# A change to a kernel

A Trainium2 kernel in Tile. Each change is traced through the code before it is run; then its result is given, and at the end why.

## The inputs

From the reference program:

~~~python
D_MODEL = 2048
BATCH = 1
SEQ = 128
DEPTH = 1
DEC_BATCH = 1
DEC_SEQ = 512
PAST_LEN = 256
GRID_W = 64
HEAD_DIM = 128
ATTN_WIDTH = D_MODEL // 2
NA_HEADS = ATTN_WIDTH // HEAD_DIM
POOL_WIDTH = D_MODEL - ATTN_WIDTH
POOL_GROUPS = 4
POOL_GROUP_WIDTH = POOL_WIDTH // POOL_GROUPS
POOL_WINDOWS = (2, 4, 8, 16)
MIX_WIDTH = ATTN_WIDTH + POOL_WIDTH
IN_WIDTH = 3 * ATTN_WIDTH + POOL_WIDTH
WIN_R_MAX = 8
WIN_C = 16
STRIP_C = 2 * WIN_C
Q_BLOCK = 128
D_FF = ((8 * D_MODEL + 3 * 256 - 1) // (3 * 256)) * 256
EPS = 1e-6
NEG = -1e30
kernel_name = "hybrid_natten_poolmix_flow_step"
_drawn_inputs = setup_inputs
def setup_inputs(seed: int = 0) -> dict:
    key = jax.random.key(seed)
    ks = jax.random.split(key, 24)
    f32 = jnp.float32
    def nrm(k, shape, scale):
        return jax.random.normal(k, shape, f32) * scale
    def gain(k, shape):
        return 1.0 + 0.05 * jax.random.normal(k, shape, f32)
    return {
        "x_prompt": nrm(ks[0], (BATCH, SEQ, D_MODEL), 1.0),
        "x_sample": nrm(ks[1], (DEC_BATCH, DEC_SEQ, D_MODEL), 1.0),
        "cache_k": nrm(ks[2], (DEC_BATCH, DEPTH, PAST_LEN, NA_HEADS, HEAD_DIM), 1.0),
        "cache_v": nrm(ks[3], (DEC_BATCH, DEPTH, PAST_LEN, NA_HEADS, HEAD_DIM), 1.0),
        "c": nrm(ks[4], (DEC_BATCH, D_MODEL), 1.0),
        "c_ctx": nrm(ks[5], (D_MODEL,), 1.0),
        "w_ada": nrm(ks[6], (DEPTH, D_MODEL, 6 * D_MODEL), 0.5 * D_MODEL ** -0.5),
        "b_ada": nrm(ks[7], (DEPTH, 6 * D_MODEL), 0.02),
        "norm1_g": gain(ks[8], (DEPTH, D_MODEL)),
        "w_in": nrm(ks[9], (DEPTH, D_MODEL, IN_WIDTH), D_MODEL ** -0.5),
        "q_norm_g": gain(ks[10], (DEPTH, HEAD_DIM)),
        "k_norm_g": gain(ks[11], (DEPTH, HEAD_DIM)),
        "rpb": nrm(ks[12], (DEPTH, NA_HEADS, 2 * WIN_R_MAX - 1, 2 * WIN_C - 1), 0.1),
        "w_pool": nrm(ks[13], (DEPTH, POOL_GROUPS, POOL_GROUP_WIDTH, POOL_GROUP_WIDTH), POOL_GROUP_WIDTH ** -0.5),
        "pool_scale": gain(ks[14], (DEPTH, POOL_WIDTH)),
        "out_norm_attn_g": gain(ks[15], (DEPTH, ATTN_WIDTH)),
        "out_norm_pool_g": gain(ks[16], (DEPTH, POOL_WIDTH)),
        "w_out": nrm(ks[17], (DEPTH, MIX_WIDTH, D_MODEL), MIX_WIDTH ** -0.5),
        "norm2_g": gain(ks[18], (DEPTH, D_MODEL)),
        "w_gate": nrm(ks[19], (DEPTH, D_MODEL, D_FF), D_MODEL ** -0.5),
        "w_up": nrm(ks[20], (DEPTH, D_MODEL, D_FF), D_MODEL ** -0.5),
        "w_down": nrm(ks[21], (DEPTH, D_FF, D_MODEL), D_FF ** -0.5),
    }
def setup_inputs(seed=0):
    import zlib
    import numpy as np
    out = dict(_drawn_inputs(seed))
    spreads = {}
    factors = {'q_norm_g': 7.568,
     'rpb': 7.637,
     'pool_scale': 5.6,
     'out_norm_attn_g': 5.533,
     'out_norm_pool_g': 5.673,
     'norm2_g': 4.224}
    for name, (base, spread) in spreads.items():
        noise = np.random.default_rng([zlib.crc32(name.encode()), seed]).standard_normal(out[name].shape)
        drawn = base * np.exp(spread * noise) if base else spread * noise
        out[name] = __import__('jax').numpy.asarray(drawn.astype(out[name].dtype))
    for name, factor in factors.items():
        out[name] = (out[name] * factor).astype(out[name].dtype)
    return out
~~~

## The kernel

This version passes the check below. Parts that the changes do not touch are left out, as marked.

~~~python
from contextlib import ExitStack
import concourse.bass as bass
import concourse.tile as tile
from concourse import mybir
from concourse.masks import make_identity
from concourse._compat import with_exitstack
F32 = mybir.dt.float32
F32R = mybir.dt.float32r
BF16 = mybir.dt.bfloat16
AF = mybir.ActivationFunctionType
ALU = mybir.AluOpType
AX = mybir.AxisListType
PSUM = bass.MemoryType.PSUM
P = 128
D = 2048
NKT = D // P
NT = 5
TOK = NT * P
HB = TOK // 2
SMP = 512
HEADS = 8
DH = 128
AW = 1024
# ... lines 24 to 26 left out
GRID_W = 64
ROWS = 8
WIN_C = 16
# ... lines 30 to 36 stand in the diff
def tile_hybrid_step(
    ctx: ExitStack,
    tc: tile.TileContext,
# ... lines 40 to 59 left out
    y_sample: bass.AP,
    new_k: bass.AP,
    new_v: bass.AP,
# ... lines 63 to 68 stand in the diff
        if t == NT - 1:
            return dram_ap(prompt, c0, [[D, P], [1, cn]])
        return dram_ap(sample, t * 16 * D + c0, [[D, 16], [GRID_W * D, ROWS], [1, cn]])
    const = ctx.enter_context(tc.tile_pool(name="const", bufs=1))
    dram = ctx.enter_context(tc.tile_pool(name="dram", bufs=1, space=bass.MemoryType.DRAM))
# ... lines 74 to 77 left out
    wp_cm = tc.tile_pool(name="wp", bufs=1)
    wp = wp_cm.__enter__()
    def five(tag):
        return t5.tile([P, 512], F32, tag=("ta", "tb")[tag], name=("ta", "tb")[tag], bufs=5)
# ... lines 82 to 88 left out
    ident = const.tile([P, P], F32, name="ident")
    make_identity(nc, ident)
    ones = const.tile([P, P], F32, name="ones")
# ... lines 92 to 101 left out
    gqk = const.tile([P, 2], F32, name="gqk")
    nc.vector.tensor_scalar(gqk[:, 0:1], vec[:, V_QG : V_QG + 1], DH**-0.5, None, op0=ALU.mult)
    nc.vector.tensor_copy(gqk[:, 1:2], vec[:, V_KG : V_KG + 1])
    ssa = const.tile([P, NT, HEADS], F32, name="ssa")
# ... lines 106 to 109 left out
        hi = [hp.tile([P, TOK], F32R, tag=f"hi{k}", name=f"{which}hi{k}") for k in range(NKT)]
        lo = [hp.tile([P, TOK], F32R, tag=f"lo{k}", name=f"{which}lo{k}") for k in range(NKT)]
        return hi, lo
    def split(raw, lo_eng):
        hi = wp.tile([P, 512], F32R, tag="whi", name="whi", bufs=5)
        lo = wp.tile([P, 512], F32R, tag="wlo", name="wlo", bufs=5)
        nc.scalar.copy(hi, raw)
        lo_eng.tensor_tensor(lo, raw, hi.bitcast(F32), op=ALU.subtract)
        return hi, lo
    def load_raw():
        return wp.tile([P, 1024], F32, tag="raw", name="raw", bufs=3)
    def load_k(w, k0, nk, cols, raw=None):
        raw = load_raw() if raw is None else raw
        r3 = raw.rearrange("p (k n) -> p k n", k=nk)
        at = 0
        for c0, cn in cols:
            nc.sync.dma_start(
                r3[:, :, at : at + cn],
                w[k0 * P : (k0 + nk) * P, c0 : c0 + cn].rearrange("(k p) n -> p k n", p=P),
            )
            at += cn
        return raw
    def mm3(out, xhi, xlo, whi, wlo, first, last):
        mm(out, lhsT=xhi, rhs=whi, start=first, stop=False)
        mm(out, lhsT=xhi, rhs=wlo, start=False, stop=False)
        mm(out, lhsT=xlo, rhs=whi, start=False, stop=last)
# ... lines 136 to 141 left out
        lo_eng.tensor_tensor(lo, h, hi.bitcast(F32), op=ALU.subtract)
    def transpose_h(xn, c0, kt, psum, pool, which, hi, lo, lo_eng):
        ps_s = psum.tile([P, 512], F32, tag="tp", name="ps_s")
        ps_p = psum.tile([P, P], F32, tag="tq", name="ps_p")
        for t in range(4):
            nc.tensor.transpose(ps_s[:, t * P : (t + 1) * P], xn[t][:, c0 : c0 + P], ident)
        nc.tensor.transpose(ps_p, xn[4][:, c0 : c0 + P], ident)
        modulate(which, kt, hi, lo, ps_s, ps_p, pool, lo_eng)
    h_hi, h_lo = alloc_h("h")
    with (
        tc.tile_pool(name="start", bufs=1) as sp,
# ... lines 153 to 189 stand in the diff
                bsc = vec[:, V_BADA + sc_vec * NKT + k0 :][:, :n].unsqueeze(2).broadcast_to([P, n, 2])
                gain = vec[:, v_n + k0 :][:, :n].unsqueeze(2).broadcast_to([P, n, 2])
                dst = gs[which][:, k0 : k0 + n, :]
                nc.vector.tensor_tensor(dst, scale, bsc, op=ALU.add)
                nc.vector.scalar_tensor_tensor(dst, dst, 1.0, gain, op0=ALU.add, op1=ALU.mult)
# ... lines 195 to 201 stand in the diff
        for t in range(NT):
            xt = sp.tile([P, D], F32, tag=f"x{t}", name=f"x{t}")
            nc.sync.dma_start(xt, token_ap(x_sample, x_prompt, t, 0, D))
            junk = sp.tile([P, D], BF16, tag="junk", name="junk")
            nc.scalar.activation(junk, xt, AF.Square, accum_out=ss1[:, t : t + 1])
# ... lines 207 to 232 stand in the diff
                nc.scalar.dma_start(v_s[slot][:, vc], vacc[t][vb])
            nc.scalar.dma_start(new_v[:, vc], vacc[4][vb])
            for t, slot, h0 in ((0, 2, 64), (1, 3, 64), (2, 2, 0), (3, 3, 0)):
                nc.scalar.dma_start(v_s[slot, h0 : h0 + 64, vc], vacc[t][vb][h0 : h0 + 64, :])
    def run(gens):
        for g in gens:
            next(g, None)
    def drain(*gens):
        for g in gens:
            for _ in g:
                pass
    def gemm_in(cols, psum, bg):
        n = sum(cn for _, cn in cols)
        ps = [psum.tile([P, 512], F32, tag="g", name="g", bufs=NT)[:, :n] for _ in range(NT)]
        per = 1024 // n
        for k0 in range(0, NKT, per):
            raw = load_k(w_in, k0, per, cols)
            for i in range(2):
                whi, wlo = split(raw[:, i * 512 : i * 512 + 512], nc.gpsimd)
                for j in range(per // 2):
                    kt = k0 + i * per // 2 + j
                    wc = slice(j * n, j * n + n)
                    for t in range(NT):
                        tk = slice(t * P, (t + 1) * P)
                        mm3(ps[t], h_hi[kt][:, tk], h_lo[kt][:, tk], whi[:, wc], wlo[:, wc], kt == 0, kt == NKT - 1)
                    for g, steps in bg:
                        run([g] * steps)
        return ps
    def to_sbuf(ps):
# ... lines 262 to 272 stand in the diff
            for i in range(2):
                for s in range(2):
                    part, cs = raw[:, i * 512 : i * 512 + 512], c4[:, k0 + i, s : s + 1]
                    if k0 + i == 0:
                        nc.vector.tensor_scalar(acc[:, s, :], part, cs, None, op0=ALU.mult)
                    else:
# ... lines 279 to 287 stand in the diff
            for s in range(2):
                tr = psum.tile([P, 512], F32, tag="o", name="tr")
                for q in range(4):
                    nc.tensor.transpose(tr[:, q * P : (q + 1) * P], acc[:, s, q * P : (q + 1) * P], ident)
                nc.vector.tensor_reduce(
                    red[:, :, s], tr.rearrange("p (c k) -> p c k", c=4), axis=AX.X, op=ALU.add
                )
            if kind == 2:
                bg = vec[:, V_BADA + 5 * NKT + 4 * n :][:, :4].unsqueeze(2).broadcast_to([P, 4, 2])
                nc.vector.tensor_tensor(g2c[:, 4 * n : 4 * n + 4, :], red, bg, op=ALU.add)
            elif kind == 1:
                finish_mod(which, 4 * n, 4, red, None, 3, 4)
            else:
                finish_mod(which, 4 * n, 4, None, red, 3, 4)
# ... lines 302 to 312 stand in the diff
        for g in gens:
            yield from g
    def attention(pair, ev, ap, psum):
        kn_out = new_k.rearrange("p (h d) -> p h d", d=DH)
# ... lines 317 to 330 stand in the diff
            if t == 4:
# ... lines 332 to 368 stand in the diff
            nc.sync.dma_start(vt[:, 0:7, :], v_s[:, :, hc].rearrange("c p d -> p c d"))
            nc.sync.dma_start(vt[:, 7:9, :], cache_v[:, hc].rearrange("(c p) d -> p c d", p=P))
            rt = ap.tile([P, RW], F32, tag="rt", name="rt", bufs=1)
            first = RPB_PAD + head * RPB_H + 7 * 31 + 15 - 16 + RW - 1
            nc.sync.dma_start(rt, dram_ap(rpb, rpb.shape[0] - 1 - first, [[1, 16], [31, 8], [1, RW]]))
            bm = ap.tile([P, 4, 256], F32, tag="bm", name="bm", bufs=1)
# ... lines 375 to 381 left out
            ):
                cols = sn // 8
                src = rt[:, RW - 1 - r0 :]
                src = bass.AP(tensor=src.tensor, offset=src.offset, ap=[list(src.ap[0]), [-1, cols], [-31, 8]])
                nc.gpsimd.tensor_tensor(
                    bm[:, cb, s0 : s0 + sn].rearrange("p (c r) -> p c r", r=8),
                    src,
# ... lines 389 to 438 stand in the diff
    at_cm = tc.tile_pool(name="att", bufs=1)
    ap = at_cm.__enter__()
    cmask = ap.tile([P, 4, 256], F32, name="cmask")
    nc.sync.dma_start(cmask, col_mask)
    kgb = ap.tile([P, DH], F32, name="kgb")
    nc.sync.dma_start(kgb, dram_ap(k_norm_g, 0, [[0, P], [1, DH]]))
    ad_cm = tc.tile_pool(name="ada", bufs=1)
    ad = ad_cm.__enter__()
    units = (
        [lambda p, n=n: ada_rows(2, 0, n, psum, p) for n in range(4)]
        + [lambda p, n=n: ada_cols(2, 1, n, psum, p) for n in range(4)]
# ... lines 450 to 463 stand in the diff
    po = po_cm.__enter__()
    z = [po.tile([P, TOK], F32, name=f"z{e}") for e in range(8)]
    sqs = po.tile([P, TOK], F32, name="sqs")
    rsp = const.tile([P, NT], F32, name="rsp")
    rsa = const.tile([P, NT], F32, name="rsa")
    def split_u(ps):
        n = ps[0].shape[-1]
        out = []
# ... lines 472 to 479 stand in the diff
        for gl in range(u[0][0].shape[-1] // 256):
            g = g0 + gl
# ... lines 482 to 493 left out
            for ct in range(2):
# ... lines 495 to 500 left out
                mm(dp, lhsT=u[4][0][:, cs], rhs=bp, start=True, stop=False)
                mm(dp, lhsT=u[4][1][:, cs], rhs=bp, start=False, stop=True)
                d = po.tile([P, TOK], F32, tag="dT", name="dT", bufs=4)
                nc.vector.tensor_tensor(d[:, 0:SMP], ds, rc[:, 0:SMP], op=ALU.mult)
# ... lines 505 to 510 stand in the diff
                yp = psum.tile([P, P], F32, tag="o", name="yp")
                for ct in range(2):
                    w_ = wpl[:, ct, et * P : et * P + P]
                    mm(ys, lhsT=w_, rhs=dT[ct][:, 0:SMP], start=ct == 0, stop=ct == 1)
# ... lines 515 to 517 left out
                scale = vec[:, V_PS + e : V_PS + e + 1]
                nc.scalar.activation(z[e][:, 0:SMP], ys, AF.Copy, scale=scale)
                nc.scalar.activation(z[e][:, SMP:TOK], yp, AF.Copy, scale=scale)
                if e == 0:
                    nc.gpsimd.tensor_tensor(sqs, z[e], z[e], op=ALU.mult)
                else:
                    sq = po.tile([P, TOK], F32, tag="sq", name="sq", bufs=1)
# ... lines 525 to 530 stand in the diff
        m_lo[kt] = hp.tile([P, TOK], F32R, tag=f"lo{kt}", name=f"mlo{kt}")
        return m_hi[kt], m_lo[kt]
    def attn_merge():
        ss = po.tile([P, NT], F32, name="ssm")
        nc.vector.tensor_reduce(ss, ssa, axis=AX.X, op=ALU.add)
        rstd(rsa, ss, NT, AW)
        yield
        for kt in range(8):
            am = po.tile([P, TOK], F32, tag="am", name="am", bufs=2)
            nc.sync.dma_start(am, a_s[kt])
            hi, lo = merged(kt)
# ... lines 542 to 544 left out
    def pool_merge(e0, e1):
        for e in range(e0, e1):
            gain = vec[:, V_OP + e : V_OP + e + 1]
            hi, lo = merged(8 + e)
# ... lines 549 to 551 left out
    def pool_stats():
        ps = psum.tile([P, NT, 2], F32, tag="o", name="pst")
        for t in range(NT):
            mm(ps[:, t, :], lhsT=sqs[:, t * P : (t + 1) * P], rhs=ones[:, 0:2], start=True, stop=True)
        ss = po.tile([P, NT], F32, name="ssp")
# ... lines 557 to 561 left out
    u_ps = gemm_in([(3 * AW + 512, 256)], psum, [(pool0, 1)])
    drain(pool0)
    pool1 = pooling(2, split_u(u_ps))
    u_ps = gemm_in([(3 * AW + 768, 256)], psum, [(pool1, 1)])
    drain(pool1)
    drain(attn_merge())
    pool2 = chain(pooling(3, split_u(u_ps)), pool_merge(6, 8), pool_stats())
    drain(pool_merge(0, 6))
    def gemm_out(n, k_from, bg):
        ps = [psum.tile([P, 512], F32, tag="g", name="g", bufs=NT) for _ in range(NT)]
        for k0 in range(k_from, k_from + 8, 2):
            raw = load_k(w_out, k0, 2, [(n * 512, 512)])
            for i in range(2):
                kt = k0 + i
                whi, wlo = split(raw[:, i * 512 : i * 512 + 512], nc.gpsimd)
                for t in range(NT):
                    tk = slice(t * P, (t + 1) * P)
# ... lines 579 to 587 left out
    ps = gemm_out(1, 0, [(pool2, 1)])
    drain(pool2)
    po_cm.__exit__(None, None, None)
    op_cm = tc.tile_pool(name="outp", bufs=1)
# ... lines 592 to 598 stand in the diff
        bb = pool.tile([P, 512], F32, tag="gbias", name="gbias", bufs=1)
        nc.sync.dma_start(bb, dram_ap(b_ada, v * D + n * 512, [[0, P], [1, 512]]))
        for s in range(2):
# ... lines 602 to 615 stand in the diff
                tiles = [op.tile([P, 512], F32, tag="xo", name="xo", bufs=NT) for _ in range(NT)]
            else:
                tiles = [five(n // 2) for _ in range(NT)]
# ... lines 619 to 627 stand in the diff
            nc.sync.dma_start(x2_s[t][:, n * 512 : n * 512 + 512], x2[n][t])
    drain(ada2)
    rs2 = const.tile([P, NT], F32, name="rs2")
    nc.vector.tensor_reduce(rs2, ss2, axis=AX.X, op=ALU.add)
# ... lines 632 to 638 left out
    fin = ctx.enter_context(tc.tile_pool(name="fin", bufs=1, reuse_waits="tile"))
    hop_cm = tc.tile_pool(name="hop", bufs=1, reuse_waits="tile")
# ... lines 641 to 655 stand in the diff
        f = pool.tile([P, 8, P], F32, tag="wf", name="wf", bufs=wf_bufs)
        nc.sync.dma_start(f[:, 4:8, :].rearrange("p s n -> p (s n)").rearrange("p (k n) -> p k n", k=2), src)
        tt = lambda o, a, b, op: nc.gpsimd.tensor_tensor(f[:, o, :], f[:, a, :], f[:, b, :], op=op)
        tt(0, 7, 5, ALU.add)
# ... lines 660 to 662 left out
        hi = pool.tile([P, 7, P], F32R, tag="xhi", name="xhi", bufs=bufs)
        lo = pool.tile([P, 7, P], F32R, tag="xlo", name="xlo", bufs=bufs)
# ... lines 665 to 670 left out
        for b, (xs, ys) in zip(ps, PRODUCTS):
# ... lines 672 to 674 left out
    def combine(ps, c):
        p1, p6, p5, p7, p3, p4, p2 = ps
        add = lambda o, a, b: nc.vector.tensor_tensor(o, a, b, op=ALU.add)
# ... lines 678 to 686 left out
    h_op = [
        (hop.tile([P, 7, HB], F32R, name=f"hop_hi{k}"), hop.tile([P, 7, HB], F32R, name=f"hop_lo{k}"))
        for k in range(8)
    ]
    def norm2(k, xa, xb, tag, bufs):
        c0 = (k % 4) * P
        f = full_f()
        pr = psum.tile([P, 512], F32, tag=tag, name="n2p", bufs=bufs)
        for j, xn in ((0, xa), (1, xb)):
            kt = k + 8 * j
# ... lines 697 to 708 left out
        for j, xn in ((0, xa), (1, xb)):
            kt = k + 8 * j
            d = f[:, 4 + 2 * j : 6 + 2 * j, :].rearrange("p s n -> p (s n)")
            nc.tensor.transpose(pr[:, j * P : (j + 1) * P], xn[4][:, c0 : c0 + P], ident)
            nc.vector.tensor_scalar(
                d[:, SMP:TOK],
                pr[:, j * P : (j + 1) * P],
                gs[2][:, kt, 1:2],
                sh[2][:, kt, 1:2],
# ... lines 718 to 727 stand in the diff
            src = w.rearrange("(h k p) n -> p k h n", h=2, p=P)[:, k, :, pair * 256 : pair * 256 + 256]
            products(ps, x_operands(src, *where), h_op[k], k == 0, k == 7)
            yield
# ... lines 731 to 734 left out
    for n, tag in ((1, 0), (3, 1)):
        tiles = [five(tag) for _ in range(NT)]
        for t in range(NT):
            nc.sync.dma_start(tiles[t], x2_s[t][:, n * 512 : n * 512 + 512])
# ... lines 739 to 744 stand in the diff
    drain(gate)
    tw_cm.__exit__(None, None, None)
    t5_cm.__exit__(None, None, None)
    gu = ctx.enter_context(tc.tile_pool(name="gu", bufs=1, side="right", reuse_waits="tile"))
    def four():
        return [gu.tile([P, HB], F32, tag="c", name="c", bufs=8) for _ in range(4)]
    for pair in range(NPAIR):
        if pair:
            ps = banks()
            drain(gate_or_up(w_gate, pair, ps, gu, 3, 3))
# ... lines 755 to 758 left out
        ps = banks()
        drain(gate_or_up(w_up, pair, ps, gu, 3, 3))
        c = four()
        combine(ps, c)
        for q in range(4):
            nc.vector.tensor_tensor(c[q], c[q], sg[q], op=ALU.mult)
# ... lines 765 to 776 stand in the diff
            for i in range(2):
                d = acc[j][:, 2 * i : 2 * i + 2, :].rearrange("p s n -> p (s n)")
                kt = 2 * j + i
                for s, sl in ((0, slice(0, SMP)), (1, slice(SMP, TOK))):
                    nc.scalar.activation(d[:, sl], d[:, sl], AF.Copy, scale=g2c[:, kt, s : s + 1])
        for t in range(NT):
            xt = dp.tile([P, 512], F32, tag="xt", name="xt", bufs=4)
            nc.sync.dma_start(xt, x2_s[t][:, j2 * 512 : j2 * 512 + 512])
            tr = psum.tile([P, 512], F32, tag="x", name="ytr", bufs=1)
            for q in range(4):
                j, i = 2 * j2 + q // 2, q % 2
                d = acc[j][:, 2 * i : 2 * i + 2, :].rearrange("p s n -> p (s n)")
                nc.tensor.transpose(tr[:, q * P : (q + 1) * P], d[:, t * P : (t + 1) * P], ident)
            nc.vector.tensor_tensor(xt, tr, xt, op=ALU.add)
# ... lines 791 to 803 stand in the diff
            else:
                c = four()
                combine(ps, c)
# ... lines 807 to 814 stand in the diff
    t = np.arange(SMP)
    order = np.array([r * GRID_W + cb * 16 + jj for cb in range(4) for jj in range(16) for r in range(ROWS)])
    mask = np.full((P, 4, 256), -1e30, np.float32)
    for cb in range(4):
        half = lambda tl, h: [tl * 16 + h * 8 + j for j in range(8)]
# ... lines 820 to 822 left out
        for jj in range(16):
            st = min(max(cb * 16 + jj - WIN_C // 2, 0), GRID_W - WIN_C)
            mask[jj * 8 : jj * 8 + 8, cb, (cols >= st) & (cols < st + WIN_C)] = 0.0
    rc = np.zeros((4, TOK), np.float32)
    def band(n, w):
        i = np.arange(n)
        lo, hi = np.clip(i - w // 2, 0, n), np.clip(i + w // 2, 0, n)
# ... lines 830 to 841 left out
def kernel(**inputs):
# ... lines 843 to 849 left out
        axis=1,
# ... lines 851 to 876 left out
    for name, a in given:
        a = np.ascontiguousarray(a)
        arrays[f"in_{name}_dram"] = a
        args.append(nc.dram_tensor(f"in_{name}_dram", a.shape, mybir.dt.from_np(a.dtype), kind="ExternalInput").ap())
    flat = [(P, D), (SMP, D), (P, AW), (P, AW)]
    for k, (shape, dtype) in enumerate(_OUTS):
        args.append(nc.dram_tensor(f"out_{k}_dram", flat[k], mybir.dt.from_np(np.dtype(dtype)), kind="ExternalOutput").ap())
# ... lines 884 to 887 left out
~~~

## The check

Each version is built for the chip and then run in the instruction-level simulator with its race detector on. The run must end, and the outputs must be finite and agree with the reference within bounds. A version can fail by a data race, a semaphore race, a deadlock, NaN or inf, wrong values, a read of memory that it has not written, or a refusal by the build. The simulator fills memory that was never written with NaN and refuses most reads of bytes that still belong to an earlier tile. Tile gives a tile its slot at its first write; tiles of one tag take their slots in the order in which the code first writes them, while other ready work may be reordered; a deadlock over slots is found when the kernel is built.

## Change 1, to the kernel above

~~~diff
--- before.py
+++ after.py
@@ -30,7 +30,7 @@
 POOL_WINDOWS = (2, 4, 8, 16)
 RPB_H = 15 * 31
 RPB_PAD = 16
-ADA_SPLIT = 9
+ADA_SPLIT = 10
 RW = 265
 V_BADA, V_C, V_CC, V_N1, V_N2, V_OA, V_OP, V_PS, V_QG, V_KG, V_COUNT = 0, 96, 112, 128, 144, 160, 168, 176, 184, 185, 186
 @with_exitstack
@@ -63,6 +63,7 @@
 ):
     nc = tc.nc
     mm = nc.tensor.matmul
+    ctx.enter_context(tc.manual_schedule(engines={mybir.EngineType.PE}))
     def dram_ap(ap, offset, pattern):
         return bass.AP(tensor=ap.tensor, offset=ap.offset + offset, ap=pattern)
     def token_ap(sample, prompt, t, c0, cn):
@@ -153,37 +154,42 @@
         tc.tile_pool(name="start_ps", bufs=1, space=PSUM) as pp,
     ):
         vacc = [[five(vb) for vb in range(2)] for _ in range(NT)]
-        def ada_start(b):
-            k0 = 2 * b
+        def ada_start(k0, n):
+            m = n * P
             acc = pp.tile([P, 512], F32, tag="ada", name="acc", bufs=1)
             for kk in range(NKT // 2):
-                raw = sp.tile([P, 2, 512], F32, tag="araw", name="araw", bufs=4)
+                raw = sp.tile([P, 2, 2 * m], F32, tag="araw", name="araw", bufs=4)
                 for half, c0 in ((0, D + k0 * P), (1, k0 * P)):
                     nc.sync.dma_start(
-                        raw[:, :, half * 256 : half * 256 + 256],
-                        w_ada[2 * kk * P : 2 * (kk + 1) * P, c0 : c0 + 256].rearrange("(k p) n -> p k n", p=P),
+                        raw[:, :, half * m : half * m + m],
+                        w_ada[2 * kk * P : 2 * (kk + 1) * P, c0 : c0 + m].rearrange("(k p) n -> p k n", p=P),
                     )
                 for i in range(2):
                     kt = 2 * kk + i
                     j = kt % 4
                     mm(
-                        acc[32 * j : 32 * j + 32, :],
+                        acc[32 * j : 32 * j + 32, 0 : 2 * m],
                         lhsT=c4[:, kt, :],
                         rhs=raw[:, i, :],
                         start=kt < 4,
                         stop=kt >= NKT - 4,
                         tile_position=(0, 32 * j),
                     )
+                yield
             au = sp.tile([P, 512], F32, tag="au", name="au", bufs=2)
-            nc.scalar.copy(au, acc)
+            nc.scalar.copy(au[:, 0 : 2 * m], acc[:, 0 : 2 * m])
+            yield
             tr = pp.tile([P, 512], F32, tag="ada", name="tr", bufs=1)
-            for q in range(4):
+            for q in range(2 * n):
                 nc.tensor.transpose(tr[:, q * P : (q + 1) * P], au[:, q * P : (q + 1) * P], ident)
             red = sp.tile([P, 4, 2], F32, tag="red", name="red", bufs=2)
             nc.vector.tensor_reduce(
-                red, tr.rearrange("p (c j s) -> p c s j", c=4, j=4)[:, :, 0:2, :], axis=AX.X, op=ALU.add
+                red[:, 0 : 2 * n, :],
+                tr[:, 0 : 2 * m].rearrange("p (c j s) -> p c s j", c=2 * n, j=4)[:, :, 0:2, :],
+                axis=AX.X,
+                op=ALU.add,
             )
-            finish_mod(1, k0, 2, red[:, 0:2, :], red[:, 2:4, :], 0, 1)
+            finish_mod(1, k0, n, red[:, 0:n, :], red[:, n : 2 * n, :], 0, 1)
         def finish_mod(which, k0, n, scale, shift, sh_vec, sc_vec):
             v_n = V_N1 if which == 1 else V_N2
             if scale is not None:
@@ -195,7 +201,7 @@
             if shift is not None:
                 bsh = vec[:, V_BADA + sh_vec * NKT + k0 :][:, :n].unsqueeze(2).broadcast_to([P, n, 2])
                 nc.vector.tensor_tensor(sh[which][:, k0 : k0 + n, :], shift, bsh, op=ALU.add)
-        ada_start(0)
+        blocks = [(0, 1), (1, 1)] + [(k, 2) for k in range(2, NKT, 2)]
         xn = []
         ss1 = sp.tile([P, NT], F32, name="ss1")
         rs1 = sp.tile([P, NT], F32, name="rs1")
@@ -207,26 +213,35 @@
             rstd(rs1[:, t : t + 1], ss1[:, t : t + 1], 1, D)
             nc.vector.tensor_scalar(xt, xt, rs1[:, t : t + 1], None, op0=ALU.mult)
             xn.append(xt)
-        ada_start(1)
-        for b in range(NKT // 2):
-            for kt in (2 * b, 2 * b + 1):
-                transpose_h(xn, kt * P, kt, pp, sp, 1, h_hi[kt], h_lo[kt], nc.vector)
-            if b + 2 < NKT // 2:
-                ada_start(b + 2)
+        def turn(kt):
+            transpose_h(xn, kt * P, kt, pp, sp, 1, h_hi[kt], h_lo[kt], nc.gpsimd)
+        for _ in ada_start(*blocks[0]):
+            pass
+        turn(0)
+        for b, (k0, n) in enumerate(blocks):
+            more = b + 1 < len(blocks)
+            ahead = ada_start(*blocks[b + 1]) if more else iter(())
+            group = 0
             for vb in range(2):
-                raw = load_k(w_in, 2 * b, 2, [(2 * AW + vb * 512, 512)])
-                ws = [split(raw[:, i * 512 : i * 512 + 512], nc.gpsimd) for i in range(2)]
+                raw = load_k(w_in, k0, n, [(2 * AW + vb * 512, 512)], load_raw()[:, 0 : n * 512])
+                ws = [split(raw[:, i * 512 : i * 512 + 512], nc.gpsimd) for i in range(n)]
                 for t in range(NT):
                     tk = slice(t * P, (t + 1) * P)
                     ps = pp.tile([P, 512], F32, tag="g", name="g", bufs=4)
-                    for i in range(2):
-                        kt = 2 * b + i
-                        mm3(ps, h_hi[kt][:, tk], h_lo[kt][:, tk], *ws[i], i == 0, i == 1)
+                    for i in range(n):
+                        kt = k0 + i
+                        mm3(ps, h_hi[kt][:, tk], h_lo[kt][:, tk], *ws[i], i == 0, i == n - 1)
                     dst = vacc[t][vb]
                     if b == 0:
                         nc.scalar.copy(dst, ps)
                     else:
                         nc.vector.tensor_tensor(dst, ps, dst, op=ALU.add)
+                    for _ in range((2, 2, 2, 3, 0, 1, 0, 0, 0, 0)[group]):
+                        next(ahead, None)
+                    if more and group >= 8:
+                        for kt in range(*{(8, 1): (0, 1), (9, 1): (1, 1), (8, 2): (0, 1), (9, 2): (1, 2)}[group, blocks[b + 1][1]]):
+                            turn(blocks[b + 1][0] + kt)
+                    group += 1
         for vb in range(2):
             vc = slice(vb * 512, vb * 512 + 512)
             for t, slot in enumerate((0, 1, 4, 5, 6)):
@@ -262,11 +277,12 @@
         out = []
         for t in range(NT):
             ev = five(0)
-            nc.scalar.copy(ev, ps[t])
+            with tc.high_priority():
+                nc.scalar.copy(ev, ps[t])
             out.append(ev)
         return out
     def ada_unit(col0, psum, pool, done):
-        acc = pool.tile([P, 2, 512], F32, tag="aacc", name="aacc", bufs=1)
+        acc = pool.tile([P, 2, 512], F32, tag="aacc", name="aacc", bufs=2)
         for k0 in range(0, NKT, 2):
             raw = pool.tile([P, 1024], F32, tag="araw", name="araw", bufs=2)
             load_k(w_ada, k0, 2, [(col0, 512)], raw)
@@ -279,9 +295,23 @@
                         nc.vector.scalar_tensor_tensor(
                             acc[:, s, :], part, cs, acc[:, s, :], op0=ALU.mult, op1=ALU.add
                         )
-            if k0 == NKT - 2:
-                done(acc)
             yield
+        yield lambda: done(acc)
+    def ada_chain(units):
+        due = []
+        for unit in units:
+            for step in unit:
+                if callable(step):
+                    due.append([3, step])
+                    continue
+                yield
+                due = [[n - 1, f] for n, f in due]
+                while due and due[0][0] <= 0:
+                    due.pop(0)[1]()
+        for _ in range(3):
+            yield
+        for _, f in due:
+            f()
     def ada_cols(which, kind, n, psum, pool):
         def done(acc):
             red = pool.tile([P, 4, 2], F32, tag="red2", name="red2", bufs=1)
@@ -302,11 +332,19 @@
         return ada_unit((3 + kind) * D + n * 512, psum, pool, done)
     def ada_rows(v, slot, n, psum, pool):
         def done(acc):
+            ps = psum.tile([P, 512], F32, tag="o", name="gr")
             for s in range(2):
-                ps = psum.tile([P, 512], F32, tag="o", name="gr")
-                mm(ps, lhsT=ones, rhs=acc[:, s, :], start=True, stop=True)
-                row = pool.tile([1, 512], F32, tag="grow", name="grow", bufs=1)
-                nc.scalar.copy(row, ps[0:1, :])
+                mm(
+                    ps[32 * s : 32 * s + 32, :],
+                    lhsT=ones[:, 0:32],
+                    rhs=acc[:, s, :],
+                    start=True,
+                    stop=True,
+                    tile_position=(0, 32 * s),
+                )
+            for s in range(2):
+                row = acc[32 * s : 32 * s + 1, s, :]
+                nc.scalar.copy(row, ps[32 * s : 32 * s + 1, :])
                 nc.sync.dma_start(g_s[slot + s : slot + s + 1, n * 512 : n * 512 + 512], row)
         return ada_unit(v * D + n * 512, psum, pool, done)
     def chain(*gens):
@@ -317,14 +355,14 @@
         qT = [ap.tile([P, TOK], F32, tag=f"qT{i}", name=f"qT{i}", bufs=2) for i in range(2)]
         kT = [ap.tile([P, 7, P], F32, tag=f"kT{i}", name=f"kT{i}", bufs=2) for i in range(2)]
         ckT = ap.tile([P, 2, 256], F32, tag="ckT", name="ckT", bufs=1)
-        ck = ap.tile([P, 2, 2, DH], F32, tag="ck", name="ck", bufs=1)
+        ck = five(1).rearrange("p (c h d) -> p c h d", c=2, h=2)
         nc.sync.dma_start(ck, cache_k[:, 2 * pair * DH : (2 * pair + 2) * DH].rearrange("(c p) (h d) -> p c h d", p=P, d=DH))
-        for t in range(NT):
+        for n, t in enumerate((4, 0, 1, 2, 3)):
             e3 = ev[t].rearrange("p (c d) -> p c d", d=DH)
-            sq = five(1).rearrange("p (c d) -> p c d", d=DH)
-            nc.gpsimd.tensor_tensor(sq, e3, e3, op=ALU.mult)
+            sq = five(1)
+            nc.scalar.activation(sq, ev[t], AF.Square)
             ss = ap.tile([P, 4], F32, tag="ss", name="ss", bufs=2)
-            nc.vector.tensor_reduce(ss, sq, axis=AX.X, op=ALU.add)
+            nc.vector.tensor_reduce(ss, sq.rearrange("p (c d) -> p c d", d=DH), axis=AX.X, op=ALU.add)
             rs = ap.tile([P, 4], F32, tag="rs", name="rs", bufs=2)
             rstd(rs, ss, 4, DH)
             nc.vector.tensor_tensor(e3, e3, rs.unsqueeze(2).broadcast_to([P, 4, DH]), op=ALU.mult)
@@ -332,37 +370,39 @@
                 kn = ap.tile([P, 2, DH], F32, tag="kn", name="kn", bufs=1)
                 nc.vector.tensor_tensor(kn, e3[:, 2:4, :], kgb.unsqueeze(1).broadcast_to([P, 2, DH]), op=ALU.mult)
                 nc.sync.dma_start(kn_out[:, 2 * pair : 2 * pair + 2, :], kn)
-            yield
-        tr = psum.tile([P, 512], F32, tag="tp", name="tr")
-        for i in range(2):
-            for c in range(2):
-                nc.tensor.transpose(tr[:, (2 * i + c) * P : (2 * i + c + 1) * P], ck[:, c, i, :], ident)
-        nc.scalar.copy(ckT.rearrange("p h n -> p (h n)"), tr)
-        tr = psum.tile([P, 512], F32, tag="tp", name="tr")
-        for c in range(4):
-            nc.tensor.transpose(tr[:, c * P : (c + 1) * P], ev[4][:, c * DH : (c + 1) * DH], ident)
-        for i in range(2):
-            nc.vector.tensor_scalar(qT[i][:, SMP:TOK], tr[:, i * P : (i + 1) * P], gqk[:, 0:1], None, op0=ALU.mult)
-            nc.vector.tensor_scalar(kT[i][:, 6, :], tr[:, (2 + i) * P : (3 + i) * P], gqk[:, 1:2], None, op0=ALU.mult)
+            if n == 1:
+                yield
+        vts, bms, ats = [], [], []
         yield
-        for i in range(2):
+        kg = gqk[:, 1:2]
+        def prompt_and_cache():
+            tr = psum.tile([P, 512], F32, tag="tp", name="tr")
+            for i in range(2):
+                for c in range(2):
+                    nc.tensor.transpose(tr[:, (2 * i + c) * P : (2 * i + c + 1) * P], ck[:, c, i, :], ident)
+            nc.scalar.copy(ckT.rearrange("p h n -> p (h n)"), tr)
+            tr = psum.tile([P, 512], F32, tag="o", name="tr")
+            for c in range(4):
+                nc.tensor.transpose(tr[:, c * P : (c + 1) * P], ev[4][:, c * DH : (c + 1) * DH], ident)
+            for i in range(2):
+                nc.scalar.activation(qT[i][:, SMP:TOK], tr[:, i * P : (i + 1) * P], AF.Copy, scale=gqk[:, 0:1])
+                nc.scalar.activation(kT[i][:, 6, :], tr[:, (2 + i) * P : (3 + i) * P], AF.Copy, scale=kg)
+        def turn_qk(i, k_tag):
             tr = psum.tile([P, 512], F32, tag="tp", name="tr")
             for t in range(4):
                 nc.tensor.transpose(tr[:, t * P : (t + 1) * P], ev[t][:, i * DH : (i + 1) * DH], ident)
             nc.scalar.activation(qT[i][:, 0:SMP], tr, AF.Copy, scale=gqk[:, 0:1])
-            yield
-            tr = psum.tile([P, 512], F32, tag="tp", name="tr")
+            tr = psum.tile([P, 512], F32, tag=k_tag, name="tr")
             for t in range(4):
                 nc.tensor.transpose(tr[:, t * P : (t + 1) * P], ev[t][:, (2 + i) * DH : (3 + i) * DH], ident)
-            kg = gqk[:, 1:2]
-            nc.vector.tensor_scalar(kT[i][:, 0:2, :], tr[:, 0:256].rearrange("p (t k) -> p t k", t=2), kg, None, op0=ALU.mult)
-            nc.vector.tensor_scalar(kT[i][:, 4:6, :], tr[:, 256:512].rearrange("p (t k) -> p t k", t=2), kg, None, op0=ALU.mult)
+            t2 = tr.rearrange("p (h t k) -> p h t k", h=2, t=2)
+            nc.vector.tensor_scalar(kT[i][:, 0:2, :], t2[:, 0], kg, None, op0=ALU.mult)
+            nc.scalar.activation(kT[i][:, 4:6, :], t2[:, 1], AF.Copy, scale=kg)
             t4 = tr.rearrange("p (t h k) -> p t h k", t=4, h=2)
             m4 = kT[i][:, 2:4, :].rearrange("p t (h k) -> p t h k", h=2)
             nc.vector.tensor_scalar(m4[:, :, 0, :], t4[:, 2:4, 0, :], kg, None, op0=ALU.mult)
-            nc.vector.tensor_scalar(m4[:, :, 1, :], t4[:, 0:2, 1, :], kg, None, op0=ALU.mult)
-            yield
-        for i in range(2):
+            nc.scalar.activation(m4[:, :, 1, :], t4[:, 0:2, 1, :], AF.Copy, scale=kg)
+        def load_head(i):
             head = 2 * pair + i
             hc = slice(head * DH, (head + 1) * DH)
             vt = ap.tile([P, 9, DH], F32, tag="vt", name="vt", bufs=2)
@@ -389,50 +429,84 @@
                     cmask[:, cb, s0 : s0 + sn].rearrange("p (c r) -> p c r", r=8),
                     op=ALU.add,
                 )
-            at = ap.tile([P, NT, DH], F32, tag="at", name="at", bufs=1)
-            yield
-            for t in range(NT):
-                tk = slice(t * P, (t + 1) * P)
-                if t < 4:
-                    s0 = (0, 1, 3, 4)[t]
-                    n, chunks = 512, (s0, s0 + 1, 7, 8)
-                    sps = psum.tile([P, 512], F32, tag="s", name="sps")
-                    mm(sps[:, 0:256], lhsT=qT[i][:, tk], rhs=kT[i][:, s0 : s0 + 2, :], start=True, stop=True)
-                    mm(sps[:, 256:512], lhsT=qT[i][:, tk], rhs=ckT[:, i, :], start=True, stop=True)
-                    nc.vector.tensor_tensor(sps[:, 0:256], sps[:, 0:256], bm[:, t, :], op=ALU.add)
-                else:
-                    n, chunks = 128, (6,)
-                    sps = psum.tile([P, 512], F32, tag="s", name="sps")
-                    mm(sps[:, 0:128], lhsT=qT[i][:, tk], rhs=kT[i][:, 6, :], start=True, stop=True)
-                st = ap.tile([P, 4], F32, tag="st", name="st", bufs=2)
-                nc.vector.tensor_reduce(st[:, 0:1], sps[:, :n], axis=AX.X, op=ALU.max, negate=True)
-                pr = five(1)
-                nc.scalar.activation(pr[:, :n], sps[:, :n], AF.Exp, bias=st[:, 0:1], accum_out=st[:, 1:2])
-                nc.vector.reciprocal(st[:, 2:3], st[:, 1:2])
-                yield
-                tr = psum.tile([P, 512], F32, tag="tp", name="tr")
-                for c in range(n // P):
-                    nc.tensor.transpose(tr[:, c * P : (c + 1) * P], pr[:, c * P : (c + 1) * P], ident)
-                pt = five(1)
-                nc.scalar.copy(pt[:, :n], tr[:, :n])
-                ops = psum.tile([P, P], F32, tag="o", name="ops")
-                for c, slot in enumerate(chunks):
-                    mm(ops, lhsT=pt[:, c * P : (c + 1) * P], rhs=vt[:, slot, :], start=c == 0, stop=c == len(chunks) - 1)
-                nc.vector.tensor_scalar(at[:, t, :], ops, st[:, 2:3], None, op0=ALU.mult)
-                yield
+            vts.append(vt)
+            bms.append(bm)
+            ats.append(ap.tile([P, NT, DH], F32, tag="at", name="at", bufs=1))
+        units = [(i, t) for i in range(2) for t in range(NT)]
+        stat, prob, chunk = {}, {}, {}
+        def scores(u):
+            i, t = units[u]
+            tk = slice(t * P, (t + 1) * P)
+            sps = psum.tile([P, 512], F32, tag="s", name="sps")
+            if t < 4:
+                s0 = (0, 1, 3, 4)[t]
+                n, chunk[u] = 512, (s0, s0 + 1, 7, 8)
+                mm(sps[:, 0:256], lhsT=qT[i][:, tk], rhs=kT[i][:, s0 : s0 + 2, :], start=True, stop=True)
+                mm(sps[:, 256:512], lhsT=qT[i][:, tk], rhs=ckT[:, i, :], start=True, stop=True)
+                nc.vector.tensor_tensor(sps[:, 0:256], sps[:, 0:256], bms[i][:, t, :], op=ALU.add)
+            else:
+                n, chunk[u] = 128, (6,)
+                mm(sps[:, 0:128], lhsT=qT[i][:, tk], rhs=kT[i][:, 6, :], start=True, stop=True)
+            st = ap.tile([P, 4], F32, tag="st", name="st", bufs=4)
+            nc.vector.tensor_reduce(st[:, 0:1], sps[:, :n], axis=AX.X, op=ALU.max, negate=True)
+            pr = five(1)
+            nc.scalar.activation(pr[:, :n], sps[:, :n], AF.Exp, bias=st[:, 0:1], accum_out=st[:, 1:2])
+            nc.vector.reciprocal(st[:, 2:3], st[:, 1:2])
+            stat[u], prob[u] = st, pr
+        def turn_p(u):
+            n = len(chunk[u])
+            tr = psum.tile([P, 512], F32, tag="tp", name="tr")
+            for c in range(n):
+                nc.tensor.transpose(tr[:, c * P : (c + 1) * P], prob[u][:, c * P : (c + 1) * P], ident)
+            pt = five(1)
+            nc.scalar.copy(pt[:, : n * P], tr[:, : n * P])
+            prob[u] = pt
+        def values(u):
+            i, t = units[u]
+            ops = psum.tile([P, P], F32, tag="o", name="ops")
+            for c, slot in enumerate(chunk[u]):
+                mm(
+                    ops,
+                    lhsT=prob[u][:, c * P : (c + 1) * P],
+                    rhs=vts[i][:, slot, :],
+                    start=c == 0,
+                    stop=c == len(chunk[u]) - 1,
+                )
+            nc.vector.tensor_scalar(ats[i][:, t, :], ops, stat[u][:, 2:3], None, op0=ALU.mult)
+            if t == 4:
+                sq = ap.tile([P, NT, DH], F32, tag="sqa", name="sqa", bufs=1)
+                nc.gpsimd.tensor_tensor(sq, ats[i], ats[i], op=ALU.mult)
+                nc.vector.tensor_reduce(ssa[:, :, 2 * pair + i], sq, axis=AX.X, op=ALU.add)
+        def turn_out(i):
+            head = 2 * pair + i
             gain = vec[:, V_OA + head : V_OA + head + 1]
             aT = ap.tile([P, TOK], F32, tag="aT", name="aT", bufs=1)
             tr = psum.tile([P, 512], F32, tag="tp", name="tr")
             for t in range(4):
-                nc.tensor.transpose(tr[:, t * P : (t + 1) * P], at[:, t, :], ident)
+                nc.tensor.transpose(tr[:, t * P : (t + 1) * P], ats[i][:, t, :], ident)
             nc.scalar.activation(aT[:, 0:SMP], tr, AF.Copy, scale=gain)
             tr = psum.tile([P, P], F32, tag="o", name="trp")
-            nc.tensor.transpose(tr, at[:, 4, :], ident)
+            nc.tensor.transpose(tr, ats[i][:, 4, :], ident)
             nc.vector.tensor_scalar(aT[:, SMP:TOK], tr, gain, None, op0=ALU.mult)
             nc.sync.dma_start(a_s[head], aT)
-            sq = ap.tile([P, NT, DH], F32, tag="sqa", name="sqa", bufs=1)
-            nc.gpsimd.tensor_tensor(sq, at, at, op=ALU.mult)
-            nc.vector.tensor_reduce(ssa[:, :, head], sq, axis=AX.X, op=ALU.add)
+        prompt_and_cache()
+        yield
+        turn_qk(0, "s")
+        load_head(0)
+        yield
+        for step in range(14):
+            if step == 0:
+                turn_qk(1, "o")
+            if step == 4:
+                load_head(1)
+            if 0 <= step - 2 < 10:
+                values(step - 2)
+            if 0 <= step - 1 < 10:
+                turn_p(step - 1)
+            if step < 10:
+                scores(step)
+            if step in (8, 13):
+                turn_out(step // 13)
             yield
     ps_cm = tc.tile_pool(name="in_ps", bufs=1, space=PSUM)
     psum = ps_cm.__enter__()
@@ -450,14 +524,16 @@
         + [lambda p, n=n: ada_cols(2, 0, n, psum, p) for n in range(4)]
         + [lambda p, n=n: ada_cols(2, 2, n, psum, p) for n in range(4)]
     )
-    ada1 = chain(*[u(ad) for u in units[:ADA_SPLIT]])
-    att = iter(())
+    ada1 = ada_chain([u(ad) for u in units[:ADA_SPLIT]])
+    atts = []
     for pair in range(4):
-        ps = gemm_in([(2 * pair * DH, 256), (AW + 2 * pair * DH, 256)], psum, [(att, 2), (ada1, 1)])
-        drain(att)
-        att = attention(pair, to_sbuf(ps), ap, psum)
-    u_ps = gemm_in([(3 * AW, 512)], psum, [(att, 2), (ada1, 1)])
-    drain(att, ada1)
+        ps = gemm_in([(2 * pair * DH, 256), (AW + 2 * pair * DH, 256)], psum, [(g, 1) for g in atts] + [(ada1, 1)])
+        drain(*atts)
+        atts = [attention(pair, to_sbuf(ps), ap, psum)]
+        run(atts)
+        run(atts)
+    u_ps = gemm_in([(3 * AW, 512)], psum, [(atts[0], 1), (ada1, 1)])
+    drain(*atts, ada1)
     ad_cm.__exit__(None, None, None)
     at_cm.__exit__(None, None, None)
     po_cm = tc.tile_pool(name="pool", bufs=1)
@@ -472,8 +548,9 @@
         for t in range(NT):
             hi = po.tile([P, 512], F32R, tag=f"uh{t}", name="uh")[:, :n]
             lo = po.tile([P, 512], F32R, tag=f"ul{t}", name="ul")[:, :n]
-            nc.scalar.copy(hi, ps[t])
-            nc.vector.tensor_tensor(lo, ps[t], hi.bitcast(F32), op=ALU.subtract)
+            with tc.high_priority():
+                nc.scalar.copy(hi, ps[t])
+                nc.vector.tensor_tensor(lo, ps[t], hi.bitcast(F32), op=ALU.subtract)
             out.append((hi, lo))
         return out
     def pooling(g0, u):
@@ -505,6 +582,7 @@
                 nc.vector.tensor_tensor(d[:, SMP:TOK], dp, rc[:, SMP:TOK], op=ALU.mult)
                 dT.append(d)
                 yield
+                yield
             for et in range(2):
                 e = 2 * g + et
                 ys = psum.tile([P, 512], F32, tag="tp", name="ys")
@@ -525,6 +603,8 @@
                     nc.gpsimd.tensor_tensor(sq, z[e], z[e], op=ALU.mult)
                     nc.gpsimd.tensor_tensor(sqs, sqs, sq, op=ALU.add)
                 yield
+                if et:
+                    yield
     m_hi, m_lo = [None] * NKT, [None] * NKT
     def merged(kt):
         m_hi[kt] = hp.tile([P, TOK], F32R, tag=f"hi{kt}", name=f"mhi{kt}")
@@ -592,7 +672,7 @@
     op = op_cm.__enter__()
     ad_cm = tc.tile_pool(name="ada2", bufs=1)
     ad = ad_cm.__enter__()
-    ada2 = chain(*[u(ad) for u in units[ADA_SPLIT:]])
+    ada2 = ada_chain([u(ad) for u in units[ADA_SPLIT:]])
     ss2 = op.tile([P, NT, 4], F32, name="ss2")
     def gate_tile(pool, slot, v, n, tag, bufs):
         g = pool.tile([P, 2, 512], F32, tag=tag, name=tag, bufs=bufs)
@@ -602,14 +682,15 @@
             nc.sync.dma_start(g[:, s, :], g_s[slot + s : slot + s + 1, n * 512 : n * 512 + 512].broadcast_to([P, 512]))
             nc.gpsimd.tensor_tensor(g[:, s, :], g[:, s, :], bb, op=ALU.add)
         return g
-    def residual(ps, n, rs, gt):
+    def residual(ps, n, rs, gt, eng):
         for t in range(NT):
             xs = x2[n][t]
             tmp = op.tile([P, 512], F32, tag="otmp", name="otmp", bufs=2)
-            nc.vector.scalar_tensor_tensor(
-                tmp, ps[t], rs[:, t : t + 1], gt[:, t // 4, :], op0=ALU.mult, op1=ALU.mult
-            )
-            nc.vector.tensor_tensor(xs, xs, tmp, op=ALU.add)
+            with tc.high_priority():
+                nc.vector.scalar_tensor_tensor(
+                    tmp, ps[t], rs[:, t : t + 1], gt[:, t // 4, :], op0=ALU.mult, op1=ALU.mult
+                )
+                eng.tensor_tensor(xs, xs, tmp, op=ALU.add)
     for n in (1, 3, 0, 2):
         if n != 1:
             if n == 3:
@@ -619,9 +700,9 @@
             x2[n] = load_x(n, tiles)
             ps = gemm_out(n, 0, [(ada2, 1)])
         gt = gate_tile(op, 0, 2, n, "g1t", 2)
-        residual(ps, n, rsa, gt)
+        residual(ps, n, rsa, gt, nc.gpsimd)
         ps = gemm_out(n, 8, [(ada2, 1)])
-        residual(ps, n, rsp, gt)
+        residual(ps, n, rsp, gt, nc.vector if n == 2 else nc.gpsimd)
         for t in range(NT):
             jk = op.tile([P, 512], BF16, tag="ojk", name="ojk", bufs=1)
             nc.scalar.activation(jk, x2[n][t], AF.Square, accum_out=ss2[:, t, n : n + 1])
@@ -641,15 +722,16 @@
     hop = hop_cm.__enter__()
     tw_cm = tc.tile_pool(name="tw", bufs=1, reuse_waits="tile")
     tw = tw_cm.__enter__()
-    psum = ctx.enter_context(tc.tile_pool(name="ff_ps", bufs=1, space=PSUM))
+    psum = ctx.enter_context(tc.tile_pool(name="ff_ps", bufs=1, space=PSUM, reuse_waits="tile"))
     def full_f():
         return fin.tile([P, 8, HB], F32, tag="f", name="f", bufs=2)
-    def y_operands(f, hi, lo):
-        sub = lambda o, a, b: nc.gpsimd.tensor_tensor(f[:, o, :], f[:, a, :], f[:, b, :], op=ALU.subtract)
+    def y_sums(f, eng):
+        sub = lambda o, a, b: eng.tensor_tensor(f[:, o, :], f[:, a, :], f[:, b, :], op=ALU.subtract)
         sub(0, 7, 6)
         sub(1, 5, 0)
         sub(2, 5, 7)
         sub(3, 4, 1)
+    def y_split(f, hi, lo):
         nc.scalar.copy(hi, f[:, 0:7, :])
         nc.vector.tensor_tensor(lo, f[:, 0:7, :], hi.bitcast(F32), op=ALU.subtract)
     def x_operands(src, pool, bufs, wf_bufs):
@@ -718,10 +800,14 @@
                 op0=ALU.mult,
                 op1=ALU.add,
             )
-        y_operands(f, *h_op[k])
+        y_sums(f, nc.gpsimd)
+        y_split(f, *h_op[k])
     def scaled(tiles):
         for t in range(NT):
-            nc.vector.tensor_scalar(tiles[t], tiles[t], rs2[:, t : t + 1], None, op0=ALU.mult)
+            if t % 2:
+                nc.scalar.activation(tiles[t], tiles[t], AF.Copy, scale=rs2[:, t : t + 1])
+            else:
+                nc.vector.tensor_scalar(tiles[t], tiles[t], rs2[:, t : t + 1], None, op0=ALU.mult)
         return tiles
     def gate_or_up(w, pair, ps, *where):
         for k in range(8):
@@ -739,6 +825,8 @@
         second.append(scaled(tiles))
     ps = banks()
     gate = gate_or_up(w_gate, 0, ps, tw, 2, 2)
+    next(gate)
+    next(gate)
     for k in range(4, 8):
         norm2(k, *second, "x", 1)
         next(gate)
@@ -765,12 +853,15 @@
             nc.sync.dma_start(f_s[pair][:, q, :], c[q])
     hop_cm.__exit__(None, None, None)
     dp = ctx.enter_context(tc.tile_pool(name="down", bufs=1, reuse_waits="tile"))
-    def d_operands(p):
+    def y_prepare(p):
         f = full_f()
         nc.sync.dma_start(f[:, 4:8, :], f_s[p])
+        y_sums(f, nc.vector)
+        return f
+    def y_finish(f):
         hi = dp.tile([P, 7, HB], F32R, tag="ohi", name="ohi", bufs=5)
         lo = dp.tile([P, 7, HB], F32R, tag="olo", name="olo", bufs=5)
-        y_operands(f, hi, lo)
+        y_split(f, hi, lo)
         return hi, lo
     def finish(j2):
         for j in (2 * j2, 2 * j2 + 1):
@@ -791,13 +882,23 @@
             nc.sync.dma_start(token_ap(y_sample, y_prompt, t, j2 * 512, 512), xt)
     acc = [None] * 8
     groups = ((0, 4), (4, 8), (8, 12), (12, 16), (16, 19), (19, 22))
+    ready = [y_finish(y_prepare(p)) for p in range(*groups[0])]
     for gi, (p0, p1) in enumerate(groups):
-        ys = [d_operands(p) for p in range(p0, p1)]
+        ys, ready, raw = ready, [], []
+        after = list(range(*groups[gi + 1])) if gi + 1 < len(groups) else []
         for j in range(8):
             ps = banks()
             for p in range(p0, p1):
                 src = w_down[2 * p * P : (2 * p + 2) * P, j * 256 : j * 256 + 256].rearrange("(k p) n -> p k n", p=P)
                 products(ps, x_operands(src, gu, 3, 3), ys[p - p0], p == p0, p == p1 - 1)
+                if j == 7 and raw:
+                    ready.append(y_finish(raw.pop(0)))
+                    if after:
+                        raw.append(y_prepare(after.pop(0)))
+            if j == 3 and after:
+                ready.append(y_finish(y_prepare(after.pop(0))))
+            if j in (4, 5) and after:
+                raw.append(y_prepare(after.pop(0)))
             if gi == 0:
                 acc[j] = dp.tile([P, 4, HB], F32, name=f"acc{j}")
                 combine(ps, [acc[j][:, q, :] for q in range(4)])
@@ -807,8 +908,13 @@
                 for q in range(4):
                     eng = nc.gpsimd if q % 2 else nc.vector
                     eng.tensor_tensor(acc[j][:, q, :], acc[j][:, q, :], c[q], op=ALU.add)
-            if gi == len(groups) - 1 and j % 2:
-                finish(j // 2)
+            if gi == len(groups) - 1 and j in (2, 4, 6):
+                finish(j // 2 - 1)
+        while raw:
+            ready.append(y_finish(raw.pop(0)))
+            if after:
+                raw.append(y_prepare(after.pop(0)))
+    finish(3)
 _OUTS = [((1, 128, 2048), "float32"), ((1, 512, 2048), "float32"), ((1, 1, 128, 8, 128), "float32"), ((1, 1, 128, 8, 128), "float32")]
 def _constants():
     import numpy as np
~~~

### Trace

1. The diff, hunk by hunk.
 - `ADA_SPLIT` goes from 9 to 10. `tc.manual_schedule` on PE fixes TensorE to the order of the code.
 - `ada_start(k0, n)` becomes a generator: `araw`, PSUM `ada`, `au`, `red`, with widths from `n`.
 - The start loop uses `blocks`, `turn`, and `ahead` between `g` groups. The `lo_eng` moves to gpsimd.
 - `to_sbuf` gets high priority. `aacc` goes to bufs 2, and `done` is deferred through `ada_chain`.
 - `ada_rows` uses one `o` tile, two 32-column matmuls, and `acc` rows 0 and 32 as the output row.
 - `attention`: `ck` moves into tag `tb`, Square goes to ScalarE, transposes use tags `tp`, `s`, `o`, and scores, turn and values become a 14-step pipeline. `vts`, `bms` and `ats` hold both heads' tiles.
 - The pair loop takes two steps of each new attention; pooling gets extra yields; `residual` takes an engine.
 - The feed-forward splits `y_operands` into sums and split, adds `reuse_waits` to `ff_ps`, and reorders the down groups.

2. Start phase: do `ada` tiles (bufs=1) cross? For block 0 the generator runs to its end, then `turn(0)`. For block 1, `(2, 2, 2, 3)` gives nine `next` calls: eight K-pairs, then the copy of `acc` into `au`. The tenth, at group 5, allocates `tr`, transposes and reduces. `acc` was last read by that copy, so `tr` follows it. Widths for n=1: `raw` is [P,2,256], `acc[..., 0:256]`, two transposes, `red[:, 0:2]`, and `finish_mod` gets 0:1 and 1:2. For n=2 they are 512 and four. These agree.

3. Are `h_hi` tiles ready before their matmuls? At b=0 (k0=0, n=1) the matmuls read kt 0, turned earlier. At group 8, `(8, 1): (0, 1)` turns kt 1; `(9, 1): (1, 1)` is empty. At b=1, the next block is (2, 2), so groups 8 and 9 turn kt 2 and 3. At the last block `more` is false and kt 14, 15 are already turned. Modulation values come at group 5, before the turns at 8 and 9.

4. `ada_chain`: `aacc` has two slots. A unit's eight yields finish, `due` gets count 3, and the next unit writes its own `acc`. After three further yields `done` runs. The third unit's `acc` begins only after eight, so two slots suffice. With ten units, the trailing three yields and the `due` loop finish the last; `drain` runs them.

5. `ada_rows`: the two matmuls write `ps[0:32]` and `ps[32:64]` of one bank with `start=True`. The Trainium skill states on the PSUM page that the zero region is bank × written quadrants, so quadrant 1's start leaves quadrant 0. The contraction is over 128 rows and the output partition matches `tile_position`. Row 32 of `ps` is copied to row 32 of `acc`, whose matmul read precedes it. Legal and written.

6. Tag `tb`, five slots: `ck` holds one until `prompt_and_cache`; each `sq` dies at its reduce. In the pipeline `pr` of u lives from step u to u+1, `pt` from u+1 to u+2. At a middle step at most about four are live, in code order. This closes.

7. Heads' tiles: `vt` has bufs=2, `bm` and `at` have bufs=1, and `load_head(1)` runs at step 4 while head 0 is still in the pipeline. Is `bm` still needed? `scores(3)` is at step 3, the last reader with t<4; `scores(4)` has t=4 and takes the other branch. So `bm` for head 1 may replace it at step 4.

8. Is `at` free at head 1's first write? The allocation reads `ats.append(ap.tile([P, NT, DH], F32, tag="at", name="at", bufs=1))`. The slot is taken at the first write, `nc.vector.tensor_scalar(ats[i][:, t, :], ops, ...)` in `values`. By hand: `values(u)` runs at step u+2.
 - Step 2: `values(0)` writes `ats[0]` column 0 and takes the slot.
 - Step 6: `values(4)` writes column 4; `sqa` reads `ats[0]`.
 - Step 7: `values(5)` has `units[5] = (1, 0)`, so it first writes `ats[1]`.
 - Step 8: `values(6)`, `turn_p(7)`, `scores(8)`, then `if step in (8, 13): turn_out(step // 13)`, that is `turn_out(0)`, which transposes `ats[0][:, t, :]` for t 0 to 4.
 So the last read of `ats[0]` comes after the first write of `ats[1]`, with one slot.

9. Can reordering rescue it by moving `turn_out(0)` ahead? The `values(5)` write needs the slot, whose release needs all `turn_out(0)` transposes. In PE code order `values(6)` stands before them. Its `ops` has tag `o` in `in_ps`, opened with `bufs=1` and given no override. That slot is released by the DVE `tensor_scalar` of `values(5)`, which is itself waiting for `at`. So PE stops at the first matmul of `values(6)`, with `turn_out(0)` behind it under `manual_schedule`. Even with a free PE order, `trp` in `turn_out(0)` is also tag `o`, first written after the `ops` tiles of `values(5)` and `values(6)`, and it is what reads `ats[0][:, 4, :]`. The cycle therefore holds: `at` slot → `trp` → `o` slot → `values(5)` evacuation → `at` slot.

10. Is pair 0 reached by this code? `attention(0, ...)` gets its first steps from `run(atts)` twice and the rest in pair 1's `gemm_in` and `drain(*atts)`, so all 14 steps are emitted. Nothing before step 8 emits `turn_out(0)`.

11. Other places, briefly. Pooling's extra yields only change pacing. `residual` on gpsimd reads `xs` and `tmp`, both SBUF; PSUM is read by the vector instruction. In the down loop, the (0, 4) group prepares four operands in advance; `ohi` has five slots, and at j=3 the fifth is made, the later ones only at j=7 as the old ones finish. `finish(j // 2 - 1)` at j=2 handles 0 and 1, and `finish(3)` ends with 6 and 7.

12. Weighing: the start phase, the deferred `done` and the feed-forward close by their lines. The single `at` slot against step 7's write and step 8's read is a cycle independent of timing, closed through the single `o` bank. It falls when slots are allotted at build, so the forecast is that the build finds a deadlock before any value is computed.

Verdict before the run: it deadlocks (chance of passing: 3 in 100).

### Result

The version deadlocked.

~~~text
DeadlockException: Deadlock detected!
Tile rt_3355 (needed by I-3356, InstDMACopy from kernel.py::413) is waiting for a slot of tag 'rt' (without tag= or offset=, a tile's tag is its name) of pool 'att' (bufs=1); all of that tag's slots are held by rt_3117.
Tile bm_3119 (needed by I-3120, InstTensorTensor from kernel.py::426) is waiting for a slot of tag 'bm' (without tag= or offset=, a tile's tag is its name) of pool 'att' (bufs=1); all of that tag's slots are held by bm_2549.
Tile at_2556 (needed by I-2702, InstTensorScalarPtr from kernel.py::475) is waiting for a slot of tag 'at' (without tag= or offset=, a tile's tag is its name) of pool 'att' (bufs=1); all of that tag's slots are held by at_2318.
Tile vt_3352 (needed by I-3353, InstDMACopy from kernel.py::409) is waiting for a slot of tag 'vt' (without tag= or offset=, a tile's tag is its name) of pool 'att' (bufs=2); all of that tag's slots are held by vt_2544, vt_3114.
Tile aacc_3073 (needed by I-3076, InstTensorScalarPtr from kernel.py::293) is waiting for a slot of tag 'aacc' (without tag= or offset=, a tile's tag is its name) of pool 'ada' (bufs=2); all of that tag's slots are held by aacc_2265, aacc_2671.
Tile araw_3179 (needed by I-3180, InstDMACopy from kernel.py::127) is waiting for a slot of tag 'araw' (without tag= or offset=, a tile's tag is its name) of pool 'ada' (bufs=2); all of that tag's slots are held by araw_3074, araw_3127.
Tile ops_2747 (needed by I-2748, InstMatmult from kernel.py::468) is waiting for a slot of tag 'o' of pool 'in_ps' (bufs=1); all of that tag's slots are held by ops_2697.
Tile whi_3039 (needed by I-3041, InstTensorCopy from kernel.py::117) is waiting for a slot of tag 'whi' (without tag= or offset=, a tile's tag is its name) of pool 'wp' (bufs=5); all of that tag's slots are held by whi_2786, whi_2841, whi_2876, whi_2910, whi_2935.
[cut]
~~~

## Trying a fix

Steps 8 and 9 found it. `at_2556` is head 1's output, waiting at its step-7 write for the slot of `at_2318`; `ops_2747` waits behind `ops_2697`. The repair is to finish `ats[0]`'s readers before `values(5)`. Emitting `turn_out(0)` in step 6 does so without more memory.

~~~diff
--- before.py
+++ after.py
@@ -506,5 +506,5 @@
             if step < 10:
                 scores(step)
-            if step in (8, 13):
+            if step in (6, 13):
                 turn_out(step // 13)
             yield
~~~

Step 6 writes the last column of `ats[0]` in `values(4)`, then `turn_out(0)` reads it; `values(5)` follows in step 7, so one `at` slot serves both heads. `6 // 13` is still 0, and tags `tp` and `o` hold only tiles whose copies can run. No tile grows. The remaining risk is a second fault hidden in later phases that the deadlock kept from being run. Chance of passing: 74 in 100.

The patched version passed the check.

The pass confirms that emitting `turn_out(0)` in step 6 breaks the cycle, and the later phases passed too; the patched version was not run on a chip. It cures the fault: one `at` slot serves both heads. It gives up the distance between `values(4)` and the transposes that read its result, which PE now meets before `values(5)` and `values(6)`. `turn_out(1)` needs no change, since its step 13 comes before the next pair's first `values`.

## Why change 1 failed

The rule comes from the check's statement of Tile slots: a tile takes its slot at its first write, in code order within a tag, so with one slot every read of the previous holder has to be able to finish without that write. Before the change each head's transposes of `at` were emitted before the next head's first write, so one slot was enough.

On a chip. The build stops while the instructions are being ordered, so no program exists and nothing reaches a chip.

The trace in hindsight. The cause was the right one. Step 8 decided it by setting the first write of `ats[1]` and the last reads of `ats[0]` in order against one slot, and step 9 added the single `o` slot and the fixed PE order; both hold.

The deadlocked build settled that reordering did not rescue the order. The patched version changes nothing but the step of `turn_out(0)`, and its pass bears out the outcome of steps 2 to 7 and 11, though not each argument alone. Step 3 leans on `modulate`, whose lines are partly left out.

To carry over. When a per-head loop becomes a pipeline across heads, find, for each tile, the step of the first write that reuses its slot and the step of the last read of the tile that holds the slot, and check that the read is emitted first or can still run without waiting on that write. Here the fixed PE order and the single `o` slot left nothing to reorder.
